# A change to a kernel

A Trainium2 kernel in raw Bass. Each change is traced through the code before it is run; then its result is given, and at the end why.

## The inputs

From the reference program:

~~~python
D_MODEL = 1024
BATCH = 1
SEQ = 512
DEPTH = 2
DEC_BATCH = 8
DEC_SEQ = 8
PAST_LEN = 4096
PAGE_SIZE = 128
N_META = 16
D_MIX = D_MODEL
D_A = D_MIX // 2
D_R = D_MIX - D_A
H_A = 4
DK = D_A // H_A
DV = D_A // H_A
CHUNK = 64
CONV_W = 4
NB_R = 8
BW_R = D_R // NB_R
C_RG = 8.0
D_FF = ((8 * D_MODEL // 3 + 127) // 128) * 128
D_IN = 4 * D_A + 2 * H_A + 2 * D_R
EPS = 1e-6
kernel_name = "hymba_deltanet_rglru_macaron_step"
_drawn_inputs = setup_inputs
def setup_inputs(seed: int = 0) -> dict:
    key = jax.random.key(seed)
    ks = iter(jax.random.split(key, 48))
    f32 = jnp.float32
    def nrm(shape, scale):
        return jax.random.normal(next(ks), shape, f32) * scale
    def gain(shape):
        return 1.0 + nrm(shape, 0.02)
    a_log = jnp.log(jax.random.uniform(next(ks), (DEPTH, H_A), f32, 1.0, 16.0))
    dtv = jnp.exp(jax.random.uniform(next(ks), (DEPTH, H_A), f32, math.log(1e-3), math.log(1e-1)))
    dt_bias = dtv + jnp.log(-jnp.expm1(-dtv))
    a_c = jax.random.uniform(next(ks), (DEPTH, D_R), f32, 0.9, 0.999)
    a_base = a_c ** (1.0 / C_RG)
    lru_lambda = jnp.log(a_base) - jnp.log1p(-a_base)
    return {
        'x_prompt': nrm((BATCH, SEQ, D_MODEL), 1.0),
        'x_sample': nrm((DEC_BATCH, DEC_SEQ, D_MODEL), 1.0),
        'state_delta': nrm((DEPTH, DEC_BATCH, H_A, DK, DV), 0.1),
        'state_delta_conv': nrm((DEPTH, DEC_BATCH, CONV_W - 1, 3 * D_A), 1.0),
        'state_lru': nrm((DEPTH, DEC_BATCH, D_R), 0.5),
        'state_lru_conv': nrm((DEPTH, DEC_BATCH, CONV_W - 1, D_R), 1.0),
        'meta_tokens': nrm((N_META, D_MODEL), 1.0),
        'norm_ffn1': gain((DEPTH, D_MODEL)),
        'w_ffn1_gate': nrm((DEPTH, D_MODEL, D_FF), D_MODEL ** -0.5),
        'w_ffn1_up': nrm((DEPTH, D_MODEL, D_FF), D_MODEL ** -0.5),
        'w_ffn1_down': nrm((DEPTH, D_FF, D_MODEL), D_FF ** -0.5),
        'norm_mix': gain((DEPTH, D_MODEL)),
        'w_in': nrm((DEPTH, D_MODEL, D_IN), D_MODEL ** -0.5),
        'conv_qkv': nrm((DEPTH, CONV_W, 3 * D_A), CONV_W ** -0.5),
        'a_log': a_log,
        'dt_bias': dt_bias,
        'norm_delta_out': gain((DEPTH, DV)),
        'conv_lru_w': nrm((DEPTH, CONV_W, D_R), CONV_W ** -0.5),
        'conv_lru_b': nrm((DEPTH, D_R), 0.01),
        'w_rgate': nrm((DEPTH, NB_R, BW_R, BW_R), BW_R ** -0.5),
        'b_rgate': nrm((DEPTH, D_R), 0.01),
        'w_igate': nrm((DEPTH, NB_R, BW_R, BW_R), BW_R ** -0.5),
        'b_igate': nrm((DEPTH, D_R), 0.01),
        'lru_lambda': lru_lambda,
        'w_out': nrm((DEPTH, D_MIX, D_MODEL), D_MIX ** -0.5),
        'norm_ffn2': gain((DEPTH, D_MODEL)),
        'w_ffn2_gate': nrm((DEPTH, D_MODEL, D_FF), D_MODEL ** -0.5),
        'w_ffn2_up': nrm((DEPTH, D_MODEL, D_FF), D_MODEL ** -0.5),
        'w_ffn2_down': nrm((DEPTH, D_FF, D_MODEL), D_FF ** -0.5),
        'norm_final': gain((D_MODEL,)),
    }
def setup_inputs(seed=0):
    import zlib
    import numpy as np
    out = dict(_drawn_inputs(seed))
    spreads = {}
    factors = {'norm_ffn1': 3.668,
     'norm_delta_out': 20.856,
     'b_rgate': 24.457,
     'b_igate': 8.0,
     'norm_ffn2': 5.239,
     'norm_final': 8.561}
    for name, (base, spread) in spreads.items():
        noise = np.random.default_rng([zlib.crc32(name.encode()), seed]).standard_normal(out[name].shape)
        drawn = base * np.exp(spread * noise) if base else spread * noise
        out[name] = __import__('jax').numpy.asarray(drawn.astype(out[name].dtype))
    for name, factor in factors.items():
        out[name] = (out[name] * factor).astype(out[name].dtype)
    return out
~~~

## The kernel

This version passes the check below. Parts that the changes do not touch are left out, as marked.

~~~python
from contextlib import ExitStack
import numpy as np
import concourse.bass as bass
from concourse import mybir
F32 = mybir.dt.float32
F32R = mybir.dt.float32r
ACT = mybir.ActivationFunctionType
ALU = mybir.AluOpType
P = 128
DEPTH, D, SEQ, N_META = 2, 1024, 512, 16
SEQS, SLEN = 8, 8
TP = N_META + SEQ
TS = SEQS * SLEN
T = TP + TS
HALF = T // 2
KT = D // P
FT = 22
FA, FB = 12, 10
H, DK, DR = 4, 128, 512
# ... lines 20 to 25 left out
CH = [TS, P, P, P, P, TP - 4 * P]
T0 = [TP, 0, P, 2 * P, 3 * P, 4 * P]
NCH = len(CH)
LEVELS = [[2, 4]] + [[2, 4, 8, 16, 32, 64]] * 4 + [[2, 4, 8]]
SUM_G = (NCH - 1) * H + SEGS * H
EPS = 1e-6
V_NM, V_N2, V_NN, V_CQ, V_CL, V_CB, V_BR, V_BI, V_LAM, V_ALOG, V_DT, V_ON = (
    0, 8, 16, 24, 72, 88, 92, 96, 100, 104, 108, 112)
NV = 113
M_TRI, M_TRIS, M_GT, M_GTS, M_L1T, M_L2, M_L4, M_L8, M_L16, M_L32, M_L64, M_ID, M_ONE = range(13)
N_MASKS, IND = 13, slice(96, 104)
LEVEL_MASK = {2: M_L2, 4: M_L4, 8: M_L8, 16: M_L16, 32: M_L32, 64: M_L64}
U_FFN = 2 * FT + 16
U_MIX = 24
U_OUT = 8
U_LAYER = 2 * U_FFN + U_MIX + U_OUT
B_FFN = (0, U_FFN + U_MIX + U_OUT)
B_MIX = U_FFN
B_OUT = U_FFN + U_MIX
AB_LAYER, AB_FFN, AB_MIX, AB_OUT = 54, (0, 35), 19, 31
CD_LAYER, CD_FFN = 22, (0, 11)
NORMS = 3
SMALL = 5
LRU_A, LRU_D = 5, 11
# ... lines 50 to 62 left out
    for s, at in LEVEL_MASK.items():
# ... lines 64 to 69 left out
def build(nc, I, O):
    ctx = ExitStack()
    def sb(name, shape, dt=F32, stack=ctx):
        return stack.enter_context(nc.sbuf_tensor(name, shape, dt))
    def sem(name):
        return ctx.enter_context(nc.semaphore(name))
    with ctx:
        x = sb("x", [P, KT, T])
        with ExitStack() as st:
            h_hi, h_lo = sb("h_hi", [P, KT, T], F32R, st), sb("h_lo", [P, KT, T], F32R, st)
        with ExitStack() as st:
            y1, attn1, kdec1, vn1, r_s, v_new, o_s, qs = (
# ... lines 82 to 87 stand in the diff
        rms, rstd = sb("rms", [P, T]), sb("rstd", [P, T])
        gain0 = sb("gain0", [P, KT])
        vec = sb("vec", [P, NV])
        w_ba = sb("w_ba", [P, KT * 8])
# ... lines 92 to 97 left out
        mask = sb("mask", [P, N_MASKS, P])
# ... lines 99 to 112 left out
        with ExitStack() as st:
            mid_hi, mid_lo = (sb(n, [P, FA, T], F32R, st) for n in ("mid_hi", "mid_lo"))
# ... lines 115 to 118 left out
        with ExitStack() as st:
# ... lines 120 to 125 left out
            sb("gap0", [P, KT * T - 3 * PAD - 5 * H * P - 7 * SP_N], F32, st)
            lt = sb("lt", [P, 4, T], F32, st)
            with ExitStack() as inner:
                sq_q = sb("sq_q", [P, 4, T], F32, inner)
            kdec0, vn0 = (sb(n, [P, H, P], F32, st) for n in ("kdec0", "vn0"))
            after_r = sb("after_r", [P, 2, P], F32R, st)
            gr_hi, gr_lo = (sb(n, [P, H, P], F32R, st) for n in ("gr_hi", "gr_lo"))
# ... lines 133 to 139 stand in the diff
        vseg = cp[:, :, :].rearrange("p a t -> p (a t)")[:, 0:SEGS * P].rearrange("p (s d) -> p s d", s=SEGS)
        ks_t = acc[:, 0:4 * TS].rearrange("p (b k t) -> p b k t", b=2, k=2)
        pair = [ctx.enter_context(nc.psum_tensor(f"pair{n}", [P, 2, 512], F32)) for n in "ABCD"]
        PA0, PA1, PB0, PB1, PC0, PC1, PD0, PD1 = (pair[i // 2][:, i % 2, :] for i in range(8))
# ... lines 144 to 155 left out
        states_out, seqs_out, y_out, y_stored = (sem(n) for n in (
# ... lines 157 to 163 left out
        gelu_done, ri_done, lru_a, lru_d, silu_z_done = (sem(n) for n in (
# ... lines 165 to 169 left out
        y0_tmp, y0_done, z0_done, z_init, nz_done, p_done, zp_done, z_upd, zt_done, y_upd = (sem(n) for n in (
# ... lines 171 to 173 left out
        o_done, o_sq_done, o_step, o_rms_done, on_done, ot_done, og_done = (sem(n) for n in (
            "o_done", "o_sq_done", "o_step", "o_rms_done", "on_done", "ot_done", "og_done"))
        seg_done, kst_done, kstt_done, vseg_done, segkv_done, seg_s_done = (sem(n) for n in (
            "seg_done", "kst_done", "kstt_done", "vseg_done", "segkv_done", "seg_s_done"))
        oy_hi_done, oy_done = (sem(n) for n in (
# ... lines 179 to 181 left out
        def lv(c, k):
            return sum(len(LEVELS[i]) for i in range(c)) + k
        LV = lv(NCH, 0)
        def at(l, c, k, g):
# ... lines 186 to 202 left out
        def bank(b, n, m):
            return b[0:n, 0:H * m].rearrange("p (h m) -> p h m", h=H)
# ... lines 205 to 208 left out
        def tok_e(c, n, after):
            if c == 0:
                return e_gs[0:n, after * H:(after + 1) * H]
            if c == NCH - 1:
                return e_gt[0:n, after * H:(after + 1) * H]
            return e_g[0:n, after * 16 + (c - 1) * H:after * 16 + c * H]
        def seg_state(h, s):
            return (s0a if h < 2 else s0b)[:, h % 2, s, :]
        PARTS = ((P, slice(1, 5)), (CH[0], slice(0, 1)), (CH[5], slice(5, 6)))
        @block.sync
        def _(eng):
            for k in range(KT):
                eng.dma_start(x[:, k, :], I["xT"][k]).then_inc(x_loaded[k], 16)
            eng.sem_inc(w_lo_done, 2)
            def load(u, pairs, src, at, n):
                with eng.Fori(0, pairs) as it:
                    for s in range(2):
                        eng.wait_ge(w_lo_done, u + it * 2 + (s + 1))
                        eng.dma_start(w_raw[:, s, 0:n], src[at + it * 2 + s]).then_inc(w_loaded[s], 16)
# ... lines 228 to 233 left out
            with eng.Fori(0, DEPTH) as l:
                ffn(l, 0)
                load(l * U_LAYER + B_MIX, U_MIX // 2, I["win"], l * U_MIX, KT * P)
                load(l * U_LAYER + B_OUT, U_OUT // 2, I["wout"], l * U_OUT, KT * P)
                ffn(l, 1)
            for k in range(KT):
# ... lines 240 to 247 stand in the diff
            def apart(sem, value):
                eng.reg_mov(count, value)
                eng.wait_ge(mask_loaded, 16)
                eng.wait_ge(sem, count)
            eng.dma_start(gain0[:, :], I["gain0"]).then_inc(gain_loaded, 16)
            eng.dma_start(mask[:, :, :], I["mask"]).then_inc(mask_loaded, 16)
            with eng.Fori(0, DEPTH) as l:
                eng.wait_ge(rstd_done, l * NORMS + 1)
# ... lines 256 to 259 left out
                with eng.Fori(0, U_MIX // 2) as it:
                    for s in range(2):
                        eng.wait_ge(w_hi_done, u + it * 2 + (s + 1))
                        eng.tensor_tensor(w_lo[:, s, 0:KT * P], w_raw[:, s, 0:KT * P],
                                          w_hi[:, s, 0:KT * P].bitcast(F32), ALU.subtract).then_inc(w_lo_done, 1)
# ... lines 265 to 280 left out
                apart(lru_d, l * (4 * LRU_D) + 4 * LRU_D + 1)
                eng.dma_start(O["conv"][l], conv_new[:, :, :]).then_inc(states_out, 16)
                eng.dma_start(O["lru"][l], lru_new[:, :, :]).then_inc(states_out, 16)
                spread(2)
                apart(seg_s_done, l * H + H)
                eng.dma_start(O["ds"][l * 2], s0a[:, :, :, :]).then_inc(seqs_out, 16)
                eng.dma_start(O["ds"][l * 2 + 1], s0b[:, :, :, :]).then_inc(seqs_out, 16)
# ... lines 288 to 294 stand in the diff
            eng.sem_inc(ss_used, 2)
            eng.sem_inc(kqv_done, 1)
            def split(u, s, n):
                eng.wait_ge(w_loaded[s], u * 8 + (16 - 8 * s))
                eng.wait_ge(unit_done, u + 1)
                eng.activation(w_hi[:, s, 0:n], w_raw[:, s, 0:n], ACT.Copy).then_inc(w_hi_done, 1)
            def new_x(m, s, gain, nsq):
# ... lines 302 to 304 left out
                eng.activation(h_hi[:, m, :], x[:, m, :], ACT.Copy, scale=gain).then_inc(h_hi_done, 1)
            def root(norm):
                eng.wait_ge(ss_used, norm * KT + (KT + 2))
                eng.activation(tiles(rms[:, :]), cols(3), ACT.Sqrt, bias=eps[:, 0:1], scale=1.0 / D).then_inc(rms_done, 1)
            def gate_up(u, ab, tg, n, prev):
# ... lines 310 to 312 left out
                def up(t, k, s):
                    eng.wait_ge(prod_done, t + 1)
                    eng.activation(mid_hi[:, k, :], prod[:, s, :], ACT.Copy).then_inc(mid_hi_done, 1)
                def turn(it, first):
# ... lines 317 to 319 left out
                    split(v + 1, 1, KT * P)
                    prev(1) if first else up(tg + it * 2 - 1, it * 2 - 1, 1)
                    split(v + 2, 0, KT * P)
                    gate(ab + it, 0)
                    split(v + 3, 1, KT * P)
                    up(tg + it * 2, it * 2, 0)
                turn(0, True)
# ... lines 327 to 333 stand in the diff
                        eng.wait_ge(taken[s], ab + it + 2)
# ... lines 335 to 341 stand in the diff
                    turn(it, False)
                return lambda s: evac(KT // 2 - 1, s)
            def ffn(l, f, prev):
                u, ab, tg = l * U_LAYER + B_FFN[f], l * AB_LAYER + AB_FFN[f], l * (2 * FT) + f * FT
                t = gate_up(u, ab, tg, FA, prev)
                t = to_x(u + 2 * FA, ab + FA // 2, FA * P, None, 0, t)
                t = gate_up(u + (2 * FA + KT), ab + (FA // 2 + 4), tg + FA, FB, t)
                eng.wait_ge(small_loaded, l * (16 * SMALL) + 16 * SMALL)
                return to_x(u + (2 * FT + KT), ab + (FT // 2 + 4), FB * P, l * NORMS + (1 + 2 * f), (V_NM, V_NN)[f], t)
            def mix(l, prev):
                u, ab = l * U_LAYER + B_MIX, l * AB_LAYER + AB_MIX
# ... lines 353 to 358 left out
                def evac_gate(c):
                    eng.wait_ge(taken[1], ab + (6 + c + 1) + 1)
                    eng.activation(y_s[:, c, :], y_s[:, c, :], ACT.Gelu_apprx_tanh).then_inc(gelu_done, 1)
                def evac_z(c):
                    eng.wait_ge(taken[c % 2], ab + (10 + c // 2 + 1) + 1)
                    eng.activation(z_s[:, c, :], z_s[:, c, :], ACT.Silu).then_inc(silu_z_done, 1)
                def w_ba_high():
                    eng.activation(w_ba_hi[:, :], w_ba[:, :], ACT.Copy).then_inc(wba_hi_done, 1)
                def squares():
                    eng.wait_ge(kqv_done, l * 12 + 13)
                    for j in range(8):
                        eng.activation((sq_k if j < 4 else sq_q)[:, j % 4, :], kqv[:, 4 + j, :], ACT.Square).then_inc(kq_sq_done, 1)
# ... lines 371 to 434 left out
                for c in range(NCH + 1):
# ... lines 436 to 444 left out
                    if c < NCH:
                        new_y(l, c, 1)
                    if c:
# ... lines 448 to 463 stand in the diff
                eng.activation(head(em, n, n), bank(PB1, n, n), ACT.Exp).then_inc(em_done, 1)
            def first_z(l, c):
                n = CH[c]
                eng.wait_ge(z0_done, l * NCH + c + 1)
                eng.activation(packed(z_c, n, LEVELS[c][0]), lower(bank(PC0, n, n), LEVELS[c][0]), ACT.Copy)
                eng.activation(head(z_m, n, n), bank(PC0, n, n), ACT.Copy).then_inc(z_init, 1)
            def new_y(l, c, k):
                n = CH[c]
                for g in range(2):
                    hs = slice(2 * g, 2 * g + 2)
                    eng.wait_ge(zt_done, at(l, c, k, g))
                    eng.activation(y_c[c % 2][0:n, hs, 0:n], bank((PD0, PD1)[g], n, n)[:, hs], ACT.Copy).then_inc(y_upd, 1)
            def scale_qs(l, c):
                n = CH[c]
                if c == 0:
                    for h in range(H):
# ... lines 480 to 482 left out
                        eng.activation(ks_t[:, h % 2, :, :], (PB0, PB1)[h % 2][:, 0:2 * n].rearrange("p (k t) -> p k t", k=2), ACT.Copy).then_inc(kst_done, 1)
# ... lines 484 to 502 left out
                eng.wait_ge(x_loaded[k], 16)
                new_x(k, k % 2, gain0[:, k:k + 1], k)
            root(0)
# ... lines 506 to 517 stand in the diff
                root(l * NORMS + 3)
        @block.vector
        def _(eng):
            def split(u, s, n):
                eng.wait_ge(w_hi_done, u + 1)
                eng.tensor_tensor(w_lo[:, s, 0:n], w_raw[:, s, 0:n], w_hi[:, s, 0:n].bitcast(F32), ALU.subtract).then_inc(w_lo_done, 1)
            def h_low(m, gain, nh):
                eng.wait_ge(h_hi_done, nh + 1)
                eng.scalar_tensor_tensor(h_lo[:, m, :], x[:, m, :], gain, h_hi[:, m, :].bitcast(F32), ALU.mult, ALU.subtract).then_inc(h_done, 1)
            def new_x(m, s, gain, nsq):
                eng.wait_ge(sq_hi_done, nsq + 1)
                eng.tensor_tensor(sq_lo[:, s, :], sq[:, s, :], sq_hi[:, s, :].bitcast(F32), ALU.subtract).then_inc(sq_done, 1)
                h_low(m, gain, nsq)
            def root(norm):
                eng.wait_ge(rms_done, norm + 1)
                eng.reciprocal(rstd[:, :], rms[:, :]).then_inc(rstd_done, 1)
                eng.wait_ge(rstd_done, norm + 1)
            def gate_up(u, ab, cd, tg, n, prev):
# ... lines 536 to 538 left out
                def up(v, use, t, k, s):
# ... lines 540 to 545 left out
                    eng.tensor_tensor(mid_lo[:, k, :], prod[:, s, :], mid_hi[:, k, :].bitcast(F32), ALU.subtract).then_inc(mid_done, 1)
                def turn(it, first):
# ... lines 548 to 551 left out
                    prev(1) if first else up(v - 1, cd + it - 1, tg + it * 2 - 1, it * 2 - 1, 1)
                    split(v + 2, 0, KT * P)
                    gate(v, 0)
                    split(v + 3, 1, KT * P)
                    up(v + 1, cd + it, tg + it * 2, it * 2, 0)
                turn(0, True)
# ... lines 558 to 564 stand in the diff
                    eng.scalar_tensor_tensor(tiles(x[:, m, :]), cols(s), weight, tiles(x[:, m, :]), ALU.mult, ALU.add).then_inc(taken[s], 1)
                    if norm is not None:
                        eng.wait_ge(taken[s], ab + it + 2)
# ... lines 568 to 574 stand in the diff
                    turn(it, False)
                return lambda s: evac(KT // 2 - 1, s)
            def ffn(l, f, prev):
                u, ab, cd, tg = l * U_LAYER + B_FFN[f], l * AB_LAYER + AB_FFN[f], l * CD_LAYER + CD_FFN[f], l * (2 * FT) + f * FT
                t = gate_up(u, ab, cd, tg, FA, prev)
                t = to_x(u + 2 * FA, ab + FA // 2, FA * P, 0.5, None, 0, t)
                t = gate_up(u + (2 * FA + KT), ab + (FA // 2 + 4), cd + FA // 2, tg + FA, FB, t)
                eng.wait_ge(taken[1], ab + (FA // 2 + 4) + 1)
                eng.wait_ge(small_loaded, l * (16 * SMALL) + 16 * SMALL)
                return to_x(u + (2 * FT + KT), ab + (FT // 2 + 4), FB * P, 0.5, l * NORMS + (1 + 2 * f), (V_NM, V_NN)[f], t)
            def mix(l, prev):
                u, ab = l * U_LAYER + B_MIX, l * AB_LAYER + AB_MIX
                la, ld = l * (4 * LRU_A), l * (4 * LRU_D)
                def evac_conv(s, m, use, j, out=None):
# ... lines 589 to 592 left out
                    eng.tensor_tensor(samples(cp[:, s, :], 3, SLEN),
                                      pair[s][:, 1, TP - HALF:HALF].rearrange("p (b t) -> p b t", b=SEQS),
                                      seq(rstd[:, TP:T]), ALU.mult).then_inc(taken[s], 1)
# ... lines 596 to 604 left out
                    else:
                        eng.wait_ge(kqv_done, l * 12 + 13)
                        eng.tensor_scalar(acc[:, 0:CONV], cp[:, s, 0:CONV], w(0), vec[:, V_CB + j - 12:V_CB + j - 11], ALU.mult, ALU.add).then_inc(conv_step, 1)
# ... lines 608 to 681 left out
                def lru_2(c):
# ... lines 683 to 693 left out
                    eng.tensor_copy(lru_new[:, c, 0:1], lt[:, 3, TP - 1:TP]).then_inc(lru_d, 1)
                    eng.tensor_copy(lru_new[:, c, 1:9], seq(lt[:, 3, TP:T])[:, :, SLEN - 1]).then_inc(lru_d, 1)
                    eng.wait_ge(gelu_done, l * 4 + (c + 1))
                    eng.tensor_tensor(y_s[:, c, :], y_s[:, c, :], lt[:, 3, :], ALU.mult).then_inc(lru_d, 1)
# ... lines 698 to 702 left out
                eng.tensor_tensor(w_ba_lo[:, :], w_ba[:, :], w_ba_hi[:, :].bitcast(F32), ALU.subtract).then_inc(wba_done, 1)
# ... lines 704 to 707 left out
                eng.tensor_tensor(tiles(z_s[0:8, 0, :]), pair[2][0:8, :, 0:HALF], tiles(rstd[0:8, :]), ALU.mult).then_inc(lg_scaled, 1)
# ... lines 709 to 730 left out
                eng.memset(s_p[:, :, :], 0.0).then_inc(s_done, 1)
                decays(l, 0)
                for c in range(NCH + 1):
                    new, old = c < NCH, c > 0
                    if new:
                        start(l, c)
# ... lines 737 to 742 stand in the diff
                    level(l, c, 0)
                    if old:
                        update(l, c - 1)
                    level(l, c, 1)
# ... lines 747 to 752 left out
                    level(l, c, 2)
                    if old:
                        o_norm(l, c - 1)
# ... lines 756 to 769 stand in the diff
                n, lc = CH[c], l * NCH + c
                tri = bh(mask[0:n, M_TRIS if c == 0 else M_TRI, 0:n], H)
                eng.wait_ge(em_done, lc + 1)
                eng.tensor_tensor(head(em, n, n), head(em, n, n), tri, ALU.mult).then_inc(emm_done, 1)
            def start(l, c):
                n, lc, y = CH[c], l * NCH + c, y_c[c % 2]
                eng.wait_ge(emm_done, lc + 1)
                eng.wait_ge(kq_done, lc + 1)
                for h in range(H):
                    ins = eng.scalar_tensor_tensor(nt[0:n, h, 0:n], PC0[0:n, h * n:(h + 1) * n], tok["bk2"][0:n, c, h:h + 1],
                                                   em[0:n, h, 0:n], ALU.mult, ALU.mult)
                ins.then_inc(nt_done, 1)
                eng.wait_ge(nt_done, lc + 1)
# ... lines 783 to 788 stand in the diff
            def scale_v(l, c):
                n, lc = CH[c], l * NCH + c
                eng.wait_ge(vt_done, lc + 1)
                eng.tensor_tensor(vn_s[c % 2][0:n, :, :], bank(PD0, n, P), bc(tk("nk", c), P), ALU.mult).then_inc(vscaled_done, 1)
            def level(l, c, k):
                if c == NCH or k >= len(LEVELS[c]):
                    return
                n, s = CH[c], LEVELS[c][k]
                m = mask[0:n, LEVEL_MASK[s], 0:n].rearrange("p (b t) -> p b t", t=2 * s)[:, :, 0:s]
                for g in range(2):
                    hs = slice(2 * g, 2 * g + 2)
                    eng.wait_ge(nz_done, at(l, c, k, g))
                    eng.tensor_tensor(packed(p_c, n, s)[:, hs], packed((PC0, PC1)[g], n, s)[:, hs],
                                      m.unsqueeze(1).to_broadcast([n, 2, n // (2 * s), s]), ALU.mult).then_inc(p_done, 1)
                for g in range(2):
                    hs = slice(2 * g, 2 * g + 2)
                    if k == 0:
                        eng.wait_ge(z_init, l * NCH + c + 1)
                    else:
                        eng.wait_ge(z_upd, at(l, c, k - 1, g))
                    eng.wait_ge(zp_done, at(l, c, k, g))
                    z = lower(head(z_m, n, n), s)[:, hs]
                    eng.tensor_tensor(z, z, packed((PC0, PC1)[g], n, s)[:, hs], ALU.subtract).then_inc(z_upd, 1)
            def residual(l, c):
                n, lc = CH[c], l * NCH + c
# ... lines 814 to 817 left out
                eng.wait_ge(vscaled_done, lc + 1)
# ... lines 819 to 822 left out
            def new_v(l, c):
                n, lc = CH[c], l * NCH + c
                eng.wait_ge(zr_done, lc + 1)
                eng.tensor_tensor(v_new[0:n, :, :], bank(PB0, n, P), bc(tk("nb", c), P), ALU.mult).then_inc(vnew_done, 1)
            def update(l, c):
                n, lc = CH[c], l * NCH + c
                if c:
                    eng.wait_ge(kv_done, l * (NCH - 1) + c)
                    for h in range(H):
                        at = (c - 1) * H + h
# ... lines 833 to 836 left out
                eng.wait_ge(av_done, lc + 1)
                eng.wait_ge(qs_scaled, lc + 1)
                eng.tensor_tensor(o_s[0:n, :, :], qs[0:n, :, :], bank(PA0, n, P), ALU.add).then_inc(o_done, 1)
                if c == 0:
                    eng.wait_ge(vnew_done, lc + 1)
# ... lines 842 to 848 left out
            def o_norm(l, c):
                n, lc, st = CH[c], l * NCH + c, l * (3 * NCH) + 3 * c
                eng.wait_ge(o_rms_done, lc + 1)
                eng.reciprocal(o_rec[0:n, :], o_rms[0:n, :]).then_inc(o_step, 1)
                eng.wait_ge(o_step, st + 2)
                eng.tensor_tensor(o_fac[0:n, :], o_rec[0:n, :], tk("rq", c), ALU.mult).then_inc(o_step, 1)
                eng.wait_ge(o_step, st + 3)
                eng.tensor_tensor(o_s[0:n, :, :], o_s[0:n, :, :], bc(o_fac[0:n, :], P), ALU.mult).then_inc(on_done, 1)
                if c == 0:
                    segments(l, 2)
            def o_gate(l, c):
                n, t0 = CH[c], T0[c]
                eng.wait_ge(ot_done, l * NCH + c + 1)
                eng.scalar_tensor_tensor(kqv[:, 8:12, t0:t0 + n], bank(PA1, P, n), vec[:, V_ON:V_ON + 1],
                                         z_s[:, :, t0:t0 + n], ALU.mult, ALU.mult).then_inc(og_done, 1)
                if c == 0:
                    segments(l, 3)
            def segments(l, h):
                n, i = CH[0], l * H + (h + 1)
                eng.tensor_tensor(vseg[0:n, :, :], bh(v_new[0:n, h, :], SEGS), bc(mask[0:n, M_GTS, IND], P), ALU.mult).then_inc(vseg_done, 1)
                eng.wait_ge(segkv_done, i)
                for s in range(SEGS):
                    at = (NCH - 1) * H + s * H + h
# ... lines 872 to 876 left out
            eng.sem_inc(lru_d, 1)
# ... lines 878 to 882 left out
            eng.tensor_copy(ones_r[:, :], mask[:, M_ONE, :]).then_inc(init_done, 1)
            eng.wait_ge(gain_loaded, 16)
            for k in range(KT):
                eng.wait_ge(x_loaded[k], 16)
                new_x(k, k % 2, gain0[:, k:k + 1], k)
            root(0)
# ... lines 889 to 900 stand in the diff
                root(l * NORMS + 3)
            for k in range(KT):
# ... lines 903 to 917 stand in the diff
                eng.wait_ge(sq_done, nsq + 1)
                for part in (sq_hi, sq_lo):
                    for half in range(2):
                        ins = eng.matmul(pair[3][:, half, 0:HALF], ones_r[:, :], part[:, s, half * HALF:(half + 1) * HALF],
                                         start=first and part is sq_hi, stop=last and part is sq_lo)
                ins.then_inc(ss_used, 1)
            def gate_up(u, ab, cd, n, norm=None):
                def turn(it, first):
                    v = u + it * 4
                    for s in range(2):
                        eng.wait_ge(taken[s], ab + it + 1)
                        product(s, 0, KT, h_hi, h_lo, v + 2 * s, (lambda k: eng.wait_ge(h_done, norm * KT + (k + 1))) if first and s == 0 and norm is not None else None)
                        if first and s == 1 and norm is not None:
                            eng.wait_ge(rms_done, norm + 1)
                        eng.wait_ge(taken[2 + s], cd + it + 1)
                        product(2 + s, 1, KT, h_hi, h_lo, v + 2 * s + 1)
# ... lines 934 to 944 stand in the diff
                with eng.Fori(1, KT // 2) as it:
                    turn(it, False)
                if norm is not None:
                    return lambda: squares(1, norm * KT + (KT - 1), last=True)
            def ffn(l, f, norm):
                u, ab, cd, tg = l * U_LAYER + B_FFN[f], l * AB_LAYER + AB_FFN[f], l * CD_LAYER + CD_FFN[f], l * (2 * FT) + f * FT
                gate_up(u, ab, cd, FA, norm)
                to_x(u + 2 * FA, ab + FA // 2, FA, None, lambda k: eng.wait_ge(mid_done, tg + (k + 1)))
                gate_up(u + (2 * FA + KT), ab + (FA // 2 + 4), cd + FA // 2, FB)
                return to_x(u + (2 * FT + KT), ab + (FT // 2 + 4), FB, norm + 1, lambda k: eng.wait_ge(mid_done, tg + (FA + k + 1)))
            def mix(l, last_squares):
                u, ab = l * U_LAYER + B_MIX, l * AB_LAYER + AB_MIX
                norm = l * NORMS + 1
                eng.wait_ge(taken[0], ab + 1)
                product(0, 0, KT, h_hi, h_lo, u, lambda k: eng.wait_ge(h_done, norm * KT + (k + 1)))
                last_squares()
                eng.wait_ge(taken[1], ab + 1)
                product(1, 1, KT, h_hi, h_lo, u + 1)
                with eng.Fori(1, 6) as it:
                    for s in range(2):
                        eng.wait_ge(taken[s], ab + it + 1)
# ... lines 966 to 974 left out
                def turn_logits():
                    eng.wait_ge(lg_scaled, l + 1)
                    for c in range(NCH):
                        n, t0 = CH[c], T0[c]
                        ins = eng.matmul(PC0[0:n, c * 8:c * 8 + 8], z_s[0:8, 0, t0:t0 + n], mask[0:8, M_ID, 0:8], start=True, stop=True)
                    ins.then_inc(logit_done, 1)
                def kq_sums():
                    for j in range(8):
                        eng.wait_ge(kq_sq_done, l * 8 + (j + 1))
                        for c in range(NCH):
                            n, t0 = CH[c], T0[c]
# ... lines 986 to 1025 left out
                for c in range(NCH + 1):
                    new, old = c < NCH, c > 0
# ... lines 1028 to 1054 left out
            def wait(c, sem, value):
                if CH[c] < P:
                    eng.reg_mov(count, value)
                    eng.wait_ge(init_done, 2)
                    value = count
                eng.wait_ge(sem, value)
            def mm(out, a, b):
                return eng.matmul(out, a, b, start=True, stop=True)
            def start(l, c):
                n, lc, t0 = CH[c], l * NCH + c, T0[c]
                tt = slice(t0, t0 + n)
# ... lines 1066 to 1077 stand in the diff
            def decays(l, c):
                n, lc = CH[c], l * NCH + c
                if c == 0:
                    wait(c, taken[1], l * AB_LAYER + AB_MIX + (U_MIX // 2 + 1))
                elif c == 2:
                    wait(c, seg_s_done, l * H + H)
                elif c > 2:
                    wait(c, s_done, l * NCH + c - 1)
                wait(c, grhs_done, lc + 1)
                for part in (gr_hi, gr_lo):
                    ins = eng.matmul(bank(PB1, n, n), after_r[0:n, c == 0, 0:n], head(part, n, n), start=part is gr_hi, stop=part is gr_lo)
                ins.then_inc(dt_done, 1)
            def first_z(l, c):
                n, lc, t0 = CH[c], l * NCH + c, T0[c]
# ... lines 1092 to 1094 left out
                wait(c, y0_done, lc + 1)
# ... lines 1096 to 1098 left out
            def level(l, c, k):
                if c == NCH or k >= len(LEVELS[c]):
                    return
                n, s = CH[c], LEVELS[c][k]
                if k:
                    turn_z(l, c, k - 1)
                    z = lower(head(z_m, n, n), s)
                else:
                    wait(c, z_init, l * NCH + c + 1)
                    wait(c, attn_done, l * NCH + c + 1)
                    z = packed(z_c, n, s)
                for g in range(2):
                    for h in (2 * g, 2 * g + 1):
                        ins = mm(packed((PC0, PC1)[g], n, s)[:, h], nt[0:n, h, 0:n], z[:, h])
                    ins.then_inc(nz_done, 1)
                for g in range(2):
                    wait(c, p_done, at(l, c, k, g))
                    if k:
                        wait(c, y_upd, at(l, c, k - 1, g))
                    for h in (2 * g, 2 * g + 1):
                        ins = mm(packed((PC0, PC1)[g], n, s)[:, h], y_c[c % 2][0:n, h, 0:n], packed(p_c, n, s)[:, h])
                    ins.then_inc(zp_done, 1)
# ... lines 1121 to 1131 left out
            def old_state(l, c):
                n, t0 = CH[c], T0[c]
# ... lines 1134 to 1144 left out
                wait(c, s0a_loaded, l * 16 + 16)
                wait(c, s0b_loaded, l * 16 + 16)
                def turn_head(h):
                    wait(c, kst_done, l * H + (h + 1))
                    eng.transpose(PA0[0:n, h * P:(h + 1) * P], ks_t[:, h % 2, 0, :], mask[:, M_ID, :])
                    eng.transpose(PA1[0:n, h * P:(h + 1) * P], ks_t[:, h % 2, 1, :], mask[:, M_ID, :]).then_inc(kstt_done, 1)
# ... lines 1151 to 1159 left out
            def z_r(l, c):
                n = CH[c]
                wait(c, r_done, l * NCH + c + 1)
                wait(c, y_upd, l * (2 * LV) + 2 * lv(c + 1, 0))
# ... lines 1164 to 1166 left out
            def update(l, c):
                n = CH[c]
                wait(c, vnew_done, l * NCH + c + 1)
# ... lines 1170 to 1178 left out
            def segments(l, h):
                i, n = l * H + (h + 1), CH[0]
                wait(0, vseg_done, i)
                if h:
                    wait(0, seg_s_done, i - 1)
                mm(PB0[:, :], kdec[0][0:n, h, :], vseg[0:n, 0:4, :])
                mm(PB1[:, :], kdec[0][0:n, h, :], vseg[0:n, 4:8, :]).then_inc(segkv_done, 1)
            def o_turned(l, c):
                n = CH[c]
                wait(c, on_done, l * NCH + c + 1)
                for h in range(H):
                    ins = eng.transpose(PA1[:, h * n:(h + 1) * n], o_s[0:n, h, :], mask[0:n, M_ID, 0:n])
                ins.then_inc(ot_done, 1)
                if c == 0:
                    segments(l, 3)
            eng.wait_ge(init_done, 2)
            for k in range(KT):
                squares(k % 2, k, k == 0, k == KT - 1)
            with eng.Fori(0, DEPTH) as l:
# ... lines 1198 to 1204 stand in the diff
_OUTS = {"y": (KT, P, T), "conv": (DEPTH, P, 16, 27), "lru": (DEPTH, P, 4, 9), "dp": (DEPTH, P, H, P), "ds": (DEPTH * 2, P, 2, SEQS, P)}
def _units(w, m_tiles):
    rows = w.shape[0]
    return w.reshape(rows // P, P, m_tiles, P).transpose(2, 1, 0, 3).reshape(m_tiles, P, rows)
def _per_tile(v):
    return np.moveaxis(v.reshape(v.shape[:-1] + (-1, P)), -1, 0).reshape(P, -1)
def _rows(v):
    return np.broadcast_to(v, (P, v.shape[0]))
def _layout(a):
    d_a = H * DK
    x = np.concatenate([a["meta_tokens"], a["x_prompt"][0], a["x_sample"].reshape(TS, D)], axis=0)
    n1, nm, n2 = a["norm_ffn1"], a["norm_mix"], a["norm_ffn2"]
    vec, wba, wri, chist, lru0, s0, wgu, wda, wdb, win, wout = ([] for _ in range(11))
    for l in range(DEPTH):
# ... lines 1219 to 1221 left out
        after = n1[l + 1] if l + 1 < DEPTH else a["norm_final"]
# ... lines 1223 to 1229 left out
        win.append(np.concatenate([u(v), u(k), u(q), np.stack([u(xr), u(gate)], axis=1).reshape(8, P, D), u(z)], axis=0))
# ... lines 1231 to 1238 left out
        chist.append(h.reshape(SEQS, TAPS - 1, 16, P).transpose(3, 2, 0, 1))
        lru0.append(a["state_lru"][l].reshape(SEQS, 4, P).transpose(2, 1, 0))
        s0.append(a["state_delta"][l].reshape(SEQS, 2, 2, DK, P).transpose(1, 3, 2, 0, 4))
        for f in ("1", "2"):
            gu = np.stack([_units(a[f"w_ffn{f}_gate"][l], FT), _units(a[f"w_ffn{f}_up"][l], FT)], axis=1)
            wgu.append(gu.reshape(2 * FT, P, D))
# ... lines 1245 to 1251 stand in the diff
            "wgu": cat(wgu), "wda": cat(wda), "wdb": cat(wdb), "win": cat(win), "wout": cat(wout)}
def _results(r):
    y = r["y"].reshape(D, T).T
    conv = r["conv"].transpose(0, 3, 2, 1).reshape(DEPTH, 27, 16 * P)
    v, k, q, xr = np.split(conv, 4, axis=2)
    qkv = np.concatenate([q, k, v], axis=2)
    lru = r["lru"].transpose(0, 3, 2, 1).reshape(DEPTH, 9, DR)
    dp = r["dp"].transpose(0, 2, 1, 3)[:, None]
# ... lines 1260 to 1263 left out
    return tuple(np.ascontiguousarray(o) for o in out)
def kernel(**inputs):
# ... lines 1266 to 1269 left out
    I = {n[3:]: nc.dram_tensor(n, v.shape, mybir.dt.from_np(v.dtype), kind="ExternalInput").ap() for n, v in arrays.items()}
    O = {n: nc.dram_tensor(f"out_{n}", s, F32, kind="ExternalOutput").ap() for n, s in _OUTS.items()}
# ... lines 1272 to 1274 left out
~~~

## The check

Each version is built for the chip and then run in the instruction-level simulator with its race detector on. The run must end, and the outputs must be finite and agree with the reference within bounds. A version can fail by a data race, a semaphore race, a deadlock, NaN or inf, wrong values, a read of memory that it has not written, or a refusal by the build. The simulator fills memory that was never written with NaN and refuses most reads of bytes that still belong to an earlier tile. The race detector takes semaphore waits and drains, with what follows from them, as order. Queue order serves between TensorE's matmuls and transposes, except in the row-tile case below; on another engine it does not order a compute instruction's write after an earlier compute instruction's read, whatever the distance. It also counts as data races, when nothing orders them, two engines on one PSUM bank and 32-partition quadrant, reads included; two matmuls from different row tiles of one tiling mode into one bank and quadrant; and two Pool instructions in which different Q7 cores both read or both write the same 16 partitions, the cores being counted from each operand's start partition. A wait on an engine's compute instruction covers its earlier compute instructions. Most reads of SBUF or PSUM bytes last written under another tensor's name are refused, padding included.

## Change 1, to the kernel above

~~~diff
--- before.py
+++ after.py
@@ -82,6 +82,7 @@
                 sb(n, [P, H, P], F32, st) for n in ("y1", "attn1", "kdec1", "vn1", "r_s", "v_new", "o_s", "qs"))
             p_c, z_c = (sb(n, [P, H * P // 2], F32, st) for n in ("p_c", "z_c"))
             s0a, s0b = (sb(n, [P, 2, SEQS, P], F32, st) for n in ("s0a", "s0b"))
+            s_p = sb("s_p", [P, H, P], F32, st)
         sb("h_room", [P, 2 * KT * T])
         w_raw = sb("w_raw", [P, 2, FA * P])
         w_hi, w_lo = sb("w_hi", [P, 2, FA * P], F32R), sb("w_lo", [P, 2, FA * P], F32R)
@@ -133,7 +134,7 @@
             sb("gap1", [P, 4 * T - 4 * H * P - 2 * P], F32, st)
             z_s = sb("z_s", [P, 4, T], F32, st)
             x_c = sb("x_c", [P, 3, T], F32, st)
-            s_p = sb("s_p", [P, H, P], F32, st)
+            sb("gap2", [P, T], F32, st)
             kqv = sb("kqv", [P, 12, T], F32, st)
             y_s = sb("y_s", [P, 4, T], F32, st)
         y_c, attn, kdec, vn_s = (y0, y1), (attn0, attn1), (kdec0, kdec1), (vn0, vn1)
@@ -240,8 +241,8 @@
                 eng.wait_ge(y_out, k + 1)
                 eng.dma_start(O["y"][k], x[:, k, :]).then_inc(y_stored, 16)
             eng.wait_ge(y_stored, 16 * KT)
-            eng.wait_ge(states_out, DEPTH * 16 * 3)
-            eng.wait_ge(seqs_out, DEPTH * 16 * 2)
+            eng.wait_ge(states_out, DEPTH * 16 * 2)
+            eng.wait_ge(seqs_out, DEPTH * 16 * 3)
         @block.gpsimd
         def _(eng):
             count = eng.alloc_register("awaited_count")
@@ -288,7 +289,7 @@
                 for c in range(3, NCH):
                     spread(c)
                 apart(s_done, l * NCH + NCH)
-                eng.dma_start(O["dp"][l], s_p[:, :, :]).then_inc(states_out, 16)
+                eng.dma_start(O["dp"][l], s_p[:, :, :]).then_inc(seqs_out, 16)
         @block.scalar
         def _(eng):
             eng.sem_inc(unit_done, 2)
@@ -327,7 +328,7 @@
                 with eng.Fori(1, n // 2) as it:
                     turn(it, False)
                 return lambda i: up(tg + (n - 1), n - 1, 1) if i else gate(ab + (n // 2 - 1), 1)
-            def to_x(u, ab, n, norm, gain_col, prev):
+            def to_x(u, ab, n, norm, gain_col, prev, split_first=True):
                 def evac(it, s):
                     if norm is not None:
                         m = it * 2 + s
@@ -335,7 +336,8 @@
                         new_x(m, s, vec[:, bass.ds(gain_col + m, 1)], norm * KT + m)
                 def turn(it, first):
                     for s in range(2):
-                        split(u + it * 2 + s, s, n)
+                        if split_first or s or not first:
+                            split(u + it * 2 + s, s, n)
                         prev(s) if first else evac(it - 1, s)
                 turn(0, True)
                 with eng.Fori(1, KT // 2) as it:
@@ -448,16 +450,21 @@
                         o_root(l, c - 1)
                     if c == 0:
                         lru_2(3)
-                    if c < NCH - 1 and len(LEVELS[c]) < 4:
-                        decays(l, c + 1)
                     if c < NCH:
                         for k in range(2, len(LEVELS[c])):
                             new_y(l, c, k)
-                            if k == 3:
-                                decays(l, c + 1)
+                    if c == 1:
+                        eng.wait_ge(lru_d, l * (4 * LRU_D) + 4 * LRU_D + 1)
+                        for j in range(4):
+                            eng.activation(mid_hi[:, 8 + j, :], y_s[:, j, :], ACT.Copy).then_inc(oy_hi_done, 1)
+                    if c < NCH - 1:
+                        decays(l, c + 1)
+                    if c == NCH - 1:
+                        split(l * U_LAYER + B_OUT, 0, KT * P)
+            def split_o(l):
                 eng.wait_ge(og_done, l * NCH + NCH)
-                for j in range(KT):
-                    eng.activation(mid_hi[:, j, :], kqv[:, 8 + j, :] if j < 4 else y_s[:, j - 4, :], ACT.Copy).then_inc(oy_hi_done, 1)
+                for j in range(4):
+                    eng.activation(mid_hi[:, j, :], kqv[:, 8 + j, :], ACT.Copy).then_inc(oy_hi_done, 1)
             def decays(l, c):
                 n = CH[c]
                 eng.wait_ge(dt_done, l * NCH + c + 1)
@@ -506,12 +513,12 @@
             with eng.Fori(0, DEPTH) as l:
                 t = ffn(l, 0, lambda s: None)
                 mix(l, t)
-                eng.wait_ge(seqs_out, l * 32 + 32)
-                t = to_x(l * U_LAYER + B_OUT, l * AB_LAYER + AB_OUT, KT * P, l * NORMS + 2, V_N2, lambda s: None)
+                t = to_x(l * U_LAYER + B_OUT, l * AB_LAYER + AB_OUT, KT * P, l * NORMS + 2, V_N2,
+                         lambda s: eng.wait_ge(seqs_out, l * 48 + 48) if s else split_o(l), split_first=False)
                 t(0)
                 t(1)
                 root(l * NORMS + 2)
-                eng.wait_ge(states_out, l * (16 * 3) + 16 * 3)
+                eng.wait_ge(states_out, l * (16 * 2) + 16 * 2)
                 t = ffn(l, 1, lambda s: None)
                 t(0)
                 t(1)
@@ -558,7 +565,7 @@
                 with eng.Fori(1, n // 2) as it:
                     turn(it, False)
                 return lambda i: up(u + (2 * n - 1), cd + (n // 2 - 1), tg + (n - 1), n - 1, 1) if i else gate(u + (2 * n - 2), 1)
-            def to_x(u, ab, n, weight, norm, gain_col, prev):
+            def to_x(u, ab, n, weight, norm, gain_col, prev, split_first=True):
                 def evac(it, s):
                     m = it * 2 + s
                     eng.wait_ge(unit_done, u + m + 3)
@@ -568,7 +575,8 @@
                         new_x(m, s, vec[:, bass.ds(gain_col + m, 1)], norm * KT + m)
                 def turn(it, first):
                     for s in range(2):
-                        split(u + it * 2 + s, s, n)
+                        if split_first or s or not first:
+                            split(u + it * 2 + s, s, n)
                         prev(s) if first else evac(it - 1, s)
                 turn(0, True)
                 with eng.Fori(1, KT // 2) as it:
@@ -737,6 +745,8 @@
                     if old:
                         residual(l, c - 1)
                     if new:
+                        masked(l, c)
+                    if new:
                         scale_v(l, c)
                     if old:
                         new_v(l, c - 1)
@@ -756,14 +766,20 @@
                     level(l, c, 3)
                     if old:
                         o_gate(l, c - 1)
+                    level(l, c, 4)
+                    level(l, c, 5)
+                    if c == 1:
+                        for j in range(4):
+                            eng.wait_ge(oy_hi_done, l * KT + (j + 1))
+                            eng.tensor_tensor(mid_lo[:, 8 + j, :], y_s[:, j, :], mid_hi[:, 8 + j, :].bitcast(F32), ALU.subtract).then_inc(oy_done, 1)
                     if c < NCH - 1:
                         decays(l, c + 1)
-                    level(l, c, 4)
-                    level(l, c, 5)
-                for j in range(KT):
-                    eng.wait_ge(oy_hi_done, l * KT + (j + 1))
-                    eng.tensor_tensor(mid_lo[:, j, :], kqv[:, 8 + j, :] if j < 4 else y_s[:, j - 4, :],
-                                      mid_hi[:, j, :].bitcast(F32), ALU.subtract).then_inc(oy_done, 1)
+                    if c == NCH - 1:
+                        split(l * U_LAYER + B_OUT, 0, KT * P)
+            def split_o(l):
+                for j in range(4):
+                    eng.wait_ge(oy_hi_done, l * KT + (j + 5))
+                    eng.tensor_tensor(mid_lo[:, j, :], kqv[:, 8 + j, :], mid_hi[:, j, :].bitcast(F32), ALU.subtract).then_inc(oy_done, 1)
             def tk(name, c):
                 return tok[name][0:CH[c], c, :]
             def decays(l, c):
@@ -783,6 +799,8 @@
                 eng.tensor_tensor(head(y, n, n), head(nt, n, n), bh(mask[0:n, M_L1T, 0:n], H), ALU.mult).then_inc(y0_tmp, 1)
                 eng.wait_ge(y0_tmp, lc + 1)
                 eng.tensor_tensor(head(y, n, n), bh(mask[0:n, M_ID, 0:n], H), head(y, n, n), ALU.subtract).then_inc(y0_done, 1)
+            def masked(l, c):
+                n, lc = CH[c], l * NCH + c
                 eng.tensor_tensor(head(attn[c % 2], n, n), bank(PC1, n, n), head(em, n, n), ALU.mult).then_inc(attn_done, 1)
                 eng.wait_ge(kt_done, lc + 1)
                 eng.tensor_tensor(kdec[c % 2][0:n, :, :], bank(PD1, n, P), bc(tok_e(c, n, 1), P), ALU.mult).then_inc(kdec_done, 1)
@@ -889,12 +907,12 @@
             with eng.Fori(0, DEPTH) as l:
                 t = ffn(l, 0, lambda s: None)
                 mix(l, t)
-                eng.wait_ge(seqs_out, l * 32 + 32)
-                t = to_x(l * U_LAYER + B_OUT, l * AB_LAYER + AB_OUT, KT * P, 1.0, l * NORMS + 2, V_N2, lambda s: None)
+                t = to_x(l * U_LAYER + B_OUT, l * AB_LAYER + AB_OUT, KT * P, 1.0, l * NORMS + 2, V_N2,
+                         lambda s: eng.wait_ge(seqs_out, l * 48 + 48) if s else split_o(l), split_first=False)
                 t(0)
                 t(1)
                 root(l * NORMS + 2)
-                eng.wait_ge(states_out, l * (16 * 3) + 16 * 3)
+                eng.wait_ge(states_out, l * (16 * 2) + 16 * 2)
                 t = ffn(l, 1, lambda s: None)
                 t(0)
                 t(1)
@@ -903,15 +921,16 @@
                 eng.scalar_tensor_tensor(x[:, k, :], x[:, k, :], vec[:, V_NN + k:V_NN + k + 1], rstd[:, :], ALU.mult, ALU.mult).then_inc(y_out, 1)
         @block.tensor
         def _(eng):
-            def product(pr, s, nk, hi, lo, u, each=None):
+            def product(pr, s, nk, hi, lo, u, each=None, tiles_at=None):
                 eng.wait_ge(w_lo_done, u + 3)
                 for k in range(nk):
                     if each:
                         each(k)
+                    at = tiles_at[k] if tiles_at else k
                     w = slice(k * P, (k + 1) * P)
                     for a, b in ((w_hi, hi), (w_hi, lo), (w_lo, hi)):
                         for half in range(2):
-                            ins = eng.matmul(pair[pr][:, half, 0:HALF], a[:, s, w], b[:, k, half * HALF:(half + 1) * HALF],
+                            ins = eng.matmul(pair[pr][:, half, 0:HALF], a[:, s, w], b[:, at, half * HALF:(half + 1) * HALF],
                                              start=k == 0 and b is hi and a is w_hi, stop=k == nk - 1 and a is w_lo)
                 ins.then_inc(unit_done, 1)
             def squares(s, nsq, first=False, last=False):
@@ -934,11 +953,11 @@
                 turn(0, True)
                 with eng.Fori(1, n // 2) as it:
                     turn(it, False)
-            def to_x(u, ab, nk, norm, wait0):
+            def to_x(u, ab, nk, norm, wait0, tiles_at=None):
                 def turn(it, first):
                     for s in range(2):
                         eng.wait_ge(taken[s], ab + it + 1)
-                        product(s, s, nk, mid_hi, mid_lo, u + it * 2 + s, wait0 if first and s == 0 else None)
+                        product(s, s, nk, mid_hi, mid_lo, u + it * 2 + s, wait0 if first and s == 0 else None, tiles_at)
                         if norm is not None and not (first and s == 0):
                             squares(1 - s, norm * KT + (it * 2 + s - 1), first=first)
                 turn(0, True)
@@ -1066,12 +1085,14 @@
                 if c == 0:
                     wait(c, lru_a, l * (4 * LRU_A) + (3 * LRU_A + 2))
                 else:
-                    wait(c, y_upd, l * (2 * LV) + 2 * lv(c, 0))
+                    wait(c, z_upd, l * (2 * LV) + 2 * lv(c, 0))
                 for h in range(H):
                     mm(PC0[0:n, h * n:(h + 1) * n], kqv[:, 4 + h, tt], kqv[:, 4 + h, tt])
                 for h in range(H):
                     ins = mm(PC1[0:n, h * n:(h + 1) * n], kqv[:, 4 + h, tt], kqv[:, 8 + h, tt])
                 ins.then_inc(kq_done, 1)
+                if c:
+                    wait(c, y_upd, l * (2 * LV) + 2 * lv(c, 0))
                 for h in range(H):
                     ins = eng.transpose(PD1[0:n, h * P:(h + 1) * P], kqv[:, 4 + h, tt], mask[:, M_ID, :])
                 ins.then_inc(kt_done, 1)
@@ -1198,7 +1219,7 @@
                 t = ffn(l, 0, l * NORMS)
                 mix(l, t)
                 t = to_x(l * U_LAYER + B_OUT, l * AB_LAYER + AB_OUT, KT, l * NORMS + 2,
-                         lambda k: eng.wait_ge(oy_done, l * KT + (k + 1)))
+                         lambda k: eng.wait_ge(oy_done, l * KT + (k + 1)), (8, 9, 10, 11, 0, 1, 2, 3))
                 t()
                 t = ffn(l, 1, l * NORMS + 2)
                 t()
@@ -1245,7 +1266,8 @@
             down = _units(a[f"w_ffn{f}_down"][l], KT)
             wda.append(down[:, :, :FA * P])
             wdb.append(down[:, :, FA * P:])
-        wout.append(_units(a["w_out"][l], KT))
+        w = a["w_out"][l]
+        wout.append(_units(np.concatenate([w[d_a:], w[:d_a]], axis=0), KT))
     cat = lambda t: np.concatenate(t, axis=0)
     return {"xT": x.T.reshape(KT, P, T), "gain0": _per_tile(n1[0]), "mask": chunk_masks(), "vec": np.stack(vec),
             "wba": np.stack(wba), "wri": np.stack(wri), "chist": np.stack(chist), "lru0": np.stack(lru0), "s0": cat(s0),
~~~

### Trace

1. Hunks in order.
   - `s_p` moves from the mid/kqv stack to the stack that overlays `h_hi`/`h_lo`. `gap2` [P, T] takes its old place.
   - Sync end waits: `states_out` 64 and `seqs_out` 96.
   - The `dp` store increments `seqs_out`.
   - Scalar `to_x` gains `split_first`.
   - The scalar chunk loop moves `decays` later, copies `y_s` into `mid_hi` tiles 8..11 at c == 1, and splits unit B_OUT at c == 5. `split_o` copies `kqv` into `mid_hi` 0..3.
   - Scalar main passes waits and `split_o` as `prev`.
   - Vector mirrors all of this. `masked` is cut out of `start`, and levels 4 and 5 come before `decays`.
   - TensorE: `product` and `to_x` take `tiles_at`. `start` waits on `z_upd` first and on `y_upd` before the PD1 transposes.
   - Host: the rows of `w_out` are rotated.

2. Space for `s_p`. T = 16 + 512 + 64 = 592, and `h_room` holds 2·8·592 = 9472 words. The overlay is eight tiles of 512 (4096), two of 256 (512), two of 2048 (4096), and now 512, so 9216 words. It fits.

3. Is `s_p` written while h is still read? The `memset(s_p...)` comes after the vector's scaled read of the logit product, `pair[2][0:8, :, 0:HALF]`, and after the evacuations that feed the mixer. Those need the h products finished. Lines 709 to 730 are left out, but the printed sequence places the memset behind them.
   Its last reader is the `dp` store. Scalar and Vector each wait for `seqs_out` at l·48 + 48 as `prev(1)`, in the first turn, and their h writes start at `evac(0, 0)` in turn 1. Three stores per layer give 48, so the full count is awaited. Sync: 2·16·3 = 96 and 2·16·2 = 64. These agree.

4. Where do `mid_hi` 8..11 and `mid_lo` 8..11 lie? The items before `lt` plus `gap0` make 8T, going by the subtraction in the gap0 line, so `lt` is at about 8T..12T, which is roughly `mid_hi` 8..11. `kdec0` through `gap1` make 4T, `z_s` is about 16T..20T, `x_c` about 20T..23T and `gap2` about 23T..24T. So `mid_lo` 8..11 is roughly `x_c` plus `gap2`, and `kqv` starts at about 24T, just past `mid_lo`. With `s_p` (512 words) still there, `kqv` would have begun 80 words inside tile 11, so the gap is needed.
   Is `lt` dead? Scalar waits `lru_d` at l·44 + 45, counting the initial 1, so all four `lru_2` bodies are done, the last product into `y_s` included. Vector's `mid_lo` write waits `oy_hi_done`, which follows. `z_s`, read until the last `o_gate`, is roughly `mid_lo` 4..7, which is no longer written.

5. Counts of `oy_hi_done`: layer 0 gives 1..4 at c == 1 and 5..8 in `split_o`. Vector waits j + 1 and then j + 5. Layer 1 starts at 8. `oy_done` likewise gives 8 per layer. Tiles (8,9,10,11,0,1,2,3) meet weight rows `w[d_a:]` then `w[:d_a]`, so the y_s rows come first. The pairing is right.

6. Early split. `split(B_OUT, 0)` waits `unit_done` at u + 1, with 2 preset, so units through u − 2 are done and slot 0 is free. Vector then writes `w_lo` slot 0 and increments `w_lo_done`. The first turn of `to_x` skips only s == 0, so no unit is split twice.

7. `masked` moved. `attn` reads PC1, and TensorE's level 0 waits `attn_done` before it rewrites PC0/PC1. `kdec` reads PD1. Scalar's overwrite of `em` in `decays(c + 1)` now follows all `new_y` of c, whose `zt_done` depends on `z_upd`, which Vector issues after `masked`. The new TensorE `z_upd` wait covers Vector's PC reads, and `y_upd` covers Scalar's PD reads before the PD1 transposes. These hold.

8. Deadlock at c == 1? Scalar waits `lru_d`, whose scalar half `lru_2(3)` was issued at c == 0. Vector waits `oy_hi_done` after its levels, so Scalar's `new_y` is fed. The vector call of `lru_2(3)` is in left-out lines. No cycle is seen in the printed lines.

9. What holds TensorE's first output product? It runs `eng.wait_ge(taken[s], ab + it + 1)`, then `w_lo_done` at u + 3, then `each(0)` = `oy_done` at l·8 + 1, and writes `pair[0]` half 0 (PA0) and half 1 (PA1) with `start=True`.
   - `taken[0]`: AB_OUT + 1 = 32 in layer 0, which is AB_MIX + 13, the count that the mixer's own evacuations reach. `decays(l, 0)` waits `taken[1]` for that same 32 before chunk 0. It does not reach into the chunks.
   - `w_lo_done`: unit B_OUT's split is now made by Vector at the end of iteration c == 5.
   - `oy_done` 1..4: made by Vector in iteration c == 1.

10. What is still reading PA1 then? In iteration c == 6, `o_turned(l, 5)` transposes into PA1 (4·16 = 64 columns, all 128 partitions) and increments `ot_done`. Vector then does `o_gate(l, 5)`: it waits `ot_done` and reads `bank(PA1, P, n)`, incrementing `og_done`.
    Before the change the first `oy_done` came only after Scalar's wait for `og_done` at l·NCH + NCH, so `each(0)` ordered product 0 after that read. Now only `oy_done` 5, awaited at k = 4, follows `og_done`. The matmuls of k = 0..3, including `start=True` into PA1, come straight after the transposes in TensorE's queue with every printed wait already met.

11. Does anything else order them? `unit_done` and `h_done` play no part, and squares write PD. Lines 1028 to 1054, the rest of TensorE's chunk loop, are left out; a wait for the last `og_done` behind the last `o_turned` is not shown, and none appears in the diff. Queue order keeps the transpose before the matmul but says nothing of Vector's read. The PSUM page of the Trainium skill has a TensorE write beside a VectorE access of one bank and quadrant as a collision that the hardware does not arbitrate. The matmul also replaces the turned values.

12. Remaining places: `split_o` on Scalar still waits `og_done` before `mid_hi` 0..3, so SBUF is safe. The `w` name in `_layout` stands beside left-out lines, with no printed conflict.

13. Weighing: the placement, counts and weight order close. The lost order between `o_gate(l, 5)` reading PA1 and the first output product writing PA1 does not, and it is met already in layer 0 on any schedule. The values would suffer too, but the race should be reported first. The forecast is a data race on the PSUM bank PA1.

Verdict before the run: it fails with a data race (chance of passing: 12 in 100).

### Result

The version failed with a data race.

~~~text
PsumBankConflict: PSUM bank conflict (core 0): DVE READ(pairA) and the earlier PE WRITE(pairA) both use PSUM bank 1, partitions 0-31, and nothing orders them: the earlier instruction is PE instruction #5189 and engine DVE is only synchronized with PE instructions through #5171.
Prior Instruction I-9043 :  PE Matmult out=[dt.float32@pairA_set+512:[[1024, 128], [1, 296]]] in=[dt.float32r@mid_hi_set+6216:[[7104, 128], [1, 296]], dt.float32r@w_lo_set+256:[[3072, 128], [1, 128]]] start_tensor_calc=False stop_tensor_calc=False tile_size=(128, 128) tile_position=(0, 0) 
Current Instruction I-4406 : DVE TensorScalarPtr wait:S[ot_done]>=R[DVE_tmp_4278] out=[dt.float32@kqv_set+5248:[[7104, 128], [592, 4], [1, 16]]] in=[dt.float32@pairA_set+512:[[1024, 128], [1, 64]], dt.float32@vec_set+112:[[113, 128], [1, 1]], dt.float32@z_s_set+512:[[2368, 128], [592, 4], [1, 16]]] op0=AluOpType.mult reverse0=False op1=AluOpType.mult reverse1=False apply_transpose=False is_tensor_scalar_addr=False is_scalar_tensor_tensor=True is_tensor_tensor_scan=False negate_second_output=False  update:S[og_done]++1
~~~

## Trying a fix

Steps 9 to 11 found it: the DVE read is `o_gate(l, 5)` in PA1 (pairA+512), the PE write product 0's last k = 2 matmul (`mid_hi` tile 10, 5920 + 296 = 6216). TensorE must await the last `og_done` first; later products follow `oy_done` 8 already.

~~~diff
--- before.py
+++ after.py
@@ -1219,4 +1219,5 @@
                 t = ffn(l, 0, l * NORMS)
                 mix(l, t)
+                eng.wait_ge(og_done, l * NCH + NCH)
                 t = to_x(l * U_LAYER + B_OUT, l * AB_LAYER + AB_OUT, KT, l * NORMS + 2,
                          lambda k: eng.wait_ge(oy_done, l * KT + (k + 1)), (8, 9, 10, 11, 0, 1, 2, 3))
~~~

`og_done` gains NCH = 6 per layer, so 6 and 12 are the last reads of PA1. PA0's reader precedes `on_done`, which the transposes awaited. `o_gate` needs only work queued before this wait, so no deadlock arises. The `y_s` tiles still come first and need no `split_o`. The remaining risk is a fault hidden behind this one, in the second half of the layer, layer 1 or left-out lines; a pass is likely. Chance of passing: 84 in 100.

The patched version passed the check.

The pass confirms that `og_done` closes the race; a chip was not tried. The patch cures it but orders more than needed: k = 0..3 no longer overlap the last gate, though half 0 writes only PA0. `product` could issue those half-0 matmuls before the wait. The early `y_s` and weight splits stay. "6 and 12 are the last reads of PA1" holds for the chunk loops; `to_x` evacuates PA1 later.

## Why change 1 failed

The deciding rule, in the message and the check's text, is one bank and quadrant used by two engines with nothing ordering them. Before the change, the first `oy_done` itself followed `og_done`, which protected PA1. The Trainium skill's PSUM page makes such accesses a chip error too when they meet at the same time, and `start=True` overwrites turned values not yet read.

The trace in hindsight. The forecast was right, and steps 9 to 11 decided it.

One loose wording: step 4, "begun 80 words inside tile 11", holds only by the sum of the sizes and if counted from the tile's end. By the sum of the sizes, `kqv` would have begun at 23·592 + 512, which is 512 words into the tile and 80 before its end; the need for the gap stands.

Steps 3, 7, 8 and 11 leaned partly on left-out lines: the reads before the memset, `turn_z`, the vector's `lru_2(3)` call, and the tail of TensorE's chunk loop. The first result settles step 11's doubt: no wait orders that read before the product. The patched version's pass shows that the other three cause no fault in the simulator.

To carry over. When a reduction is reordered so that its first operands are ready early, list what its old first wait also protected, especially another engine's last access to each PSUM bank that its first matmuls write, and check that a wait or a drain still orders that access before them.
